# A change to a kernel

A Trainium2 kernel in raw Bass. Each change is traced through the code before it is run; then its result is given, and at the end why.

## The inputs

From the reference program:

~~~python
D_MODEL = 2048
BATCH = 1
SEQ = 256
DEPTH = 2
MIX_WIDTH = D_MODEL
N_MIXERS = 4
GROUP_WIDTH = MIX_WIDTH // N_MIXERS
FN_HEADS = 4
FN_HEAD_DIM = GROUP_WIDTH // FN_HEADS
S5_GROUP_CH = 16
S5_GROUPS = GROUP_WIDTH // S5_GROUP_CH
S5_STATE = 64
HEAD_DIM = 128
ATT_HEADS = GROUP_WIDTH // HEAD_DIM
KV_HEADS = ATT_HEADS // 2
Q_BLOCK = 128
GRID_W = 64
ROPE_THETA = 10000.0
AXIS_ROT_DIM = HEAD_DIM // 2
RW_HEAD_DIM = 64
RW_HEADS = GROUP_WIDTH // RW_HEAD_DIM
RW_DECAY_LORA = 32
RW_AICL_LORA = 32
RW_GATE_LORA = 96
RW_GN_EPS = 64e-5
PEER_HEADS = 8
PEER_KEY_DIM = 128
PEER_HALF = PEER_KEY_DIM // 2
PEER_N_KEYS = 128
PEER_EXPERTS = PEER_N_KEYS * PEER_N_KEYS
PEER_TOPK = 16
PEER_CHUNK = 128
NORM_EPS = 1e-6
COL_SIZES = (GROUP_WIDTH, GROUP_WIDTH, ATT_HEADS * HEAD_DIM, KV_HEADS * HEAD_DIM,
             KV_HEADS * HEAD_DIM, GROUP_WIDTH, GROUP_WIDTH, GROUP_WIDTH, GROUP_WIDTH)
PROJ_WIDTH = sum(COL_SIZES)
kernel_name = 'hymba_style_hybrid_encoder_peer'
~~~

The reference program's inputs, by name, type and shape:

~~~text
x: float32 [1, 256, 2048]
norm_mix: float32 [2, 2048]
w_in: float32 [2, 2048, 4096]
fourier_w: float32 [2, 512, 512]
s5_lam_re: float32 [2, 2, 32, 64]
s5_lam_im: float32 [2, 2, 32, 64]
s5_log_step: float32 [2, 2, 32]
s5_b_re: float32 [2, 2, 32, 64, 16]
s5_b_im: float32 [2, 2, 32, 64, 16]
s5_c_re: float32 [2, 2, 32, 16, 64]
s5_c_im: float32 [2, 2, 32, 16, 64]
s5_d: float32 [2, 32, 16]
s5_w_glu: float32 [2, 512, 512]
attn_q_norm: float32 [2, 128]
attn_k_norm: float32 [2, 128]
rwkv_mu: float32 [2, 4, 2, 512]
rwkv_w0: float32 [2, 2, 512]
rwkv_w1: float32 [2, 2, 512, 32]
rwkv_w2: float32 [2, 2, 32, 512]
rwkv_a0: float32 [2, 2, 512]
rwkv_a1: float32 [2, 2, 512, 32]
rwkv_a2: float32 [2, 2, 32, 512]
rwkv_g1: float32 [2, 512, 96]
rwkv_g2: float32 [2, 96, 512]
rwkv_k_k: float32 [2, 512]
rwkv_k_a: float32 [2, 512]
rwkv_r_k: float32 [2, 8, 64]
rwkv_ln_w: float32 [2, 512]
rwkv_ln_b: float32 [2, 512]
branch_norm: float32 [2, 2048]
w_out: float32 [2, 2048, 2048]
norm_ffn: float32 [2, 2048]
peer_w_query: float32 [2, 2048, 1024]
peer_sub_keys: float32 [2, 8, 2, 128, 64]
peer_u: float32 [2, 16384, 2048]
peer_v: float32 [2, 16384, 2048]
~~~

## The kernel

This version passes the check below. Parts that the changes do not touch are left out, as marked.

~~~python
import math
from contextlib import ExitStack
import numpy as np
import concourse.bass as bass
from concourse import mybir
P = 128
F32 = mybir.dt.float32
U32 = mybir.dt.uint32
ALU = mybir.AluOpType
ACT = mybir.ActivationFunctionType
AX = mybir.AxisListType
DEPTH, SEQ, D = 2, 256, 2048
TB = SEQ // P
KT = D // P
GW = 512
GT = GW // P
# ... lines 17 to 19 left out
HEAD = 128
# ... lines 21 to 23 left out
NCH = SEQ // CH
CPB = P // CH
RH = 64
PEER_H, KEYS, TOPK = 8, 128, 16
EXPERTS = KEYS * KEYS
WRING = 3
TILES = KEYS
# ... lines 31 to 33 left out
DENSE = SEQ - SET * SETS
# ... lines 35 to 46 left out
ROWS = {}
# ... lines 48 to 50 left out
NROWS = sum(n for _, n in ROWS.values())
assert NROWS <= P
MIX_TABLES = ("rot", "cos", "sin", "dft_ch", "dft_seq")
def constants(mixing):
# ... lines 55 to 57 left out
    half = HEAD // 2
# ... lines 59 to 84 left out
    where, at = {}, 0
# ... lines 86 to 88 left out
    return np.concatenate([np.asarray(v, np.float64) for v in parts.values()], 1).astype(np.float32), where
class Steps:
    def __init__(self, engine, own):
        self.engine, self.own, self.count = engine, own, {}
    def __call__(self, instruction, sem=None, wait=True):
        sem = self.own if sem is None else sem
        instruction.then_inc(sem, 1)
        self.count[sem.name] = self.count.get(sem.name, 0) + 1
        if wait:
            self.engine.wait_ge(sem, self.count[sem.name])
def build(nc, t, out):
    _, where = constants(False)
    whole = ExitStack()
    with whole:
        first_sem = []
        def sem(name):
            s = whole.enter_context(nc.semaphore(name))
            first_sem.append(s)
            return s
        def sb(stack, name, shape, dt=F32):
            return stack.enter_context(nc.sbuf_tensor(name, shape, dt))
        def ps(stack, name, shape, dt=F32):
            return stack.enter_context(nc.psum_tensor(name, shape, dt))
        x = sb(whole, "x", [P, TB, D])
        consts = sb(whole, "consts", [P, where["eps_gn"][1]])
        cols = sb(whole, "cols", [P, NROWS + 96])
        pcol = cols[:, 0:NROWS]
        mus = sb(whole, "mus", [P, 16])
        layer_base = sb(whole, "layer_base", [P, 1])
        def c(name, a=None, b=None):
            lo, hi = where[name]
            return consts[:, lo if a is None else lo + a:hi if b is None else lo + b]
# ... lines 121 to 150 stand in the diff
            out_w = {"place": arena[:, 0:8192].rearrange("p (i k n) -> p i k n", i=PLACES, k=GT),
                     "in": [sem(f"out_w_in{i}") for i in range(PLACES)], "used": sem("out_w_used")}
            rwkv(nc, t, layer, sem, bank, c, col, x, mus, rwT, ycT, arena, out_w, low, first)
            KB = 1024
            W = nc.alloc_sbuf_tensor_at("ex_W", [P, TILES, DENSE], F32, offset=low)
            sb(rw, "under_W", [P, (low + 80 * KB - nc.sbuf_base) // 4])
            at = lambda name, shape, kb: nc.alloc_sbuf_tensor_at(name, shape, F32, offset=low + kb * KB)
            query = {"w": at("query_w", [P, WRING, KT, P], 16), "skT": at("skT", [P, PEER_H, KEYS], 4),
                     "sk": at("rt_sk", [P, PEER_H, 2, KEYS // 2], 0), "squares": at("rt_squares", [P, GW], 8),
# ... lines 160 to 166 stand in the diff
                def _(sp):
# ... lines 168 to 179 stand in the diff
PARTS = 4
PARTS_BEFORE = 12
PARTS_BATCH = 5
TURN_BANKS = (5, 4, 3, 2, 1, 0)
EL = 16
# ... lines 185 to 198 left out
    V, kq, sk = nc.vector, first["kq"], first["sk"]
# ... lines 200 to 204 left out
    V, kd = nc.vector, first["kd"]
# ... lines 206 to 208 left out
def prepare_keys(nc, do, col, first, i):
    V, kk, kb = nc.vector, first["kk"], first["kb"]
# ... lines 211 to 214 left out
def prepare_decays(nc, do, first, i):
    V, dec, D1, Pc, Pe, pend = nc.vector, decay(first, i), first["D1"], first["Pc"], first["Pe"], first["pend"]
# ... lines 217 to 226 left out
    do(V.reciprocal(first["IP"][:], Pc[:]), wait=False)
# ... lines 228 to 231 left out
def prepare_pairs(nc, do, first, i):
    V, AR, kk = nc.vector, first["AR"][:, i % 2], first["kk"]
    s2 = lambda a: a.rearrange("p (b s) -> p b s", b=TB)
    for d in range(2):
        do(V.scalar_tensor_tensor(AR[:, d, :, 0, :], s2(first["Pe"][:, d, :]), -1.0, s2(kk[:]), ALU.mult, ALU.mult),
           wait=False)
# ... lines 238 to 248 stand in the diff
                                                                             "turn_out")]
# ... lines 250 to 258 left out
    with ExitStack() as st:
        _, table_at = constants(True)
        tables = sb(st, "mix_tables", [P, 2048])
        def mt(name, a=None, b=None):
            lo, hi = table_at[name]
# ... lines 264 to 271 stand in the diff
        table = sb(st, "s5_table", [P, 2, 2, 1024])
# ... lines 273 to 279 stand in the diff
        bu, yb, pj_bank = bank[:, 0:4, :], bank[:, 4, :], bank[:, 6:8, :]
        bexp = [work[:, i].rearrange("p (q n) -> p q n", q=32) for i in range(2)]
        cexp = [work[:, 2 + i].rearrange("p (q n) -> p q n", q=8) for i in range(2)]
# ... lines 283 to 300 left out
        low, lowg = first["low"], first["lowg"][0:96]
# ... lines 302 to 304 left out
        with nc.Block() as block:
            @block.sync
            def _(sp):
                for n, u in enumerate(PIECES):
                    if n == 2:
                        for i, name in enumerate(("s5_b_re", "s5_b_im")):
                            sp.dma_start(raw[:, i].rearrange("p (q h) -> p q h", q=32),
                                         t[name][layer].rearrange("d (g e) p h -> (e p) (d g) h", e=2)).then_inc(raw_in, 16)
# ... lines 313 to 322 stand in the diff
                        sp.dma_start(tables[:, 0:table_at["dft_seq"][1]], t["mix_tables"]).then_inc(tables_in, 16)
                    if n == left + 1:
                        sp.wait_ge(bu_mm, 16)
                        sp.dma_start(wf, t["fourier_w"][layer].rearrange("(k p) n -> p k n", p=P)).then_inc(w_four_in, 16)
                        sp.wait_ge(table_ready, 8)
                        for d in range(2):
                            sp.dma_start(w1[:, :, 32 * d:32 * d + 32],
                                         t["rwkv_w1"][layer, d].rearrange("(k p) n -> p k n", p=P)).then_inc(w_low_in, 16)
                            sp.dma_start(w1[:, :, 64 + 32 * d:96 + 32 * d],
                                         t["rwkv_a1"][layer, d].rearrange("(k p) n -> p k n", p=P)).then_inc(w_low_in, 16)
                        sp.dma_start(g1, t["rwkv_g1"][layer].rearrange("(k p) n -> p k n", p=P)).then_inc(w_low_in, 16)
                        for d in range(2):
                            sp.dma_start(w2[32 * d:32 * d + 32, :], t["rwkv_w2"][layer, d]).then_inc(up_in, 16)
                            sp.dma_start(w2[64 + 32 * d:96 + 32 * d, :], t["rwkv_a2"][layer, d]).then_inc(up_in, 16)
                        sp.dma_start(g2, t["rwkv_g2"][layer]).then_inc(up_in, 16)
# ... lines 338 to 358 stand in the diff
                        if r == PARTS - 1:
                            mm.then_inc(piece_mm, 1)
# ... lines 361 to 373 left out
                pe.wait_ge(piece_out, 1)
                pe.wait_ge(turn_out, 8)
                def drive(i, half):
                    ct, d = order[i]
                    if i:
                        pe.wait_ge(x_ready, 2 * i - 1 + half)
                    if ct == 2 and d == 0 and half == 0:
                        pe.wait_ge(piece_out, 2)
                    for j in (2 * half, 2 * half + 1):
                        for part in range(2):
                            mm = mmul(bu[:, j, part * SEQ:part * SEQ + SEQ], BT[32 * j:32 * j + 32, part, d * 4 + ct, :],
                                      mixT[32 * j:32 * j + 32, T_B + ct, :], start=(part == 0), stop=True,
                                      skip_group_check=True)
# ... lines 387 to 476 left out
                def up(ip):
                    for u in (2, 3, 0, 1):
                        o, r = begin(), slice(32 * u, 32 * u + 32)
                        for e in range(2):
                            i = 2 * ip + e
                            mm = mmul(o[:, e * SEQ:e * SEQ + SEQ], w2[r, i * P:i * P + P], low[r, :], start=(e == 0), stop=True,
                                      skip_group_check=True)
# ... lines 484 to 490 left out
                for h_ in range(4):
                    o = begin()
                    for k in range(TB):
                        for b in range(TB):
                            at = k * 256 + b * P
# ... lines 496 to 529 left out
                for a, n in ((0, 2), (2, 1)):
                    o = begin()
                    for g in range(n):
                        for k in range(GT):
                            mm = mmul(o[:, g * SEQ:g * SEQ + SEQ], c("ones"), four(sq[a + g])[:, k, :],
                                      start=(g == 0 and k == 0), stop=(k == GT - 1), skip_group_check=True)
                    end(mm)
                parts(PARTS * left + 2 * PARTS + 1, 3)
            @block.scalar
# ... lines 539 to 548 stand in the diff
                        u = PIECES[n]
                        dst = mixT[:, 2 * u:2 * u + 2] if u < 8 else rwT[:, 2 * u - 16:2 * u - 14]
                        do(A.copy(dst, pj_bank[:, n % 2, :].rearrange("p (m s) -> p m s", m=2)), piece_out)
# ... lines 552 to 589 left out
                for h_ in range(4):
                    for b in range(TB):
                        i = 2 * h_ + b
                        do(A.activation(Pr[:, h_, b, :], S[:, h_, b, :], ACT.Exp, scale=SCALE,
                                        bias=st8[:, 1, i:i + 1], accum_out=st8[:, 2, i:i + 1]), exps_ready, wait=False)
# ... lines 595 to 602 left out
                def gates(ip):
                    for u in (2, 3, 0, 1):
# ... lines 605 to 607 left out
                        for e in range(2):
                            i, src, last = 2 * ip + e, o[:, e * SEQ:e * SEQ + SEQ], unit_out if e else None
                            if u >= 2:
                                do(A.activation(rate(first, i)[:, d], src.rearrange("p (n k) -> p n k", n=4), ACT.Sigmoid,
                                                bias=col("a0", 4 * d + i)), last)
# ... lines 613 to 638 left out
            def _(pool):
                do = Steps(pool, pool_own)
                G = nc.gpsimd
                pool.wait_ge(factor_ready, 2)
                for i, (ct, d) in enumerate(order):
                    q0 = d * 16 + ct * 4
                    lo = lambda k: factor[:, 0, k, q0:q0 + 4].unsqueeze(2).to_broadcast([P, 4, EL, EL])
                    hi = lambda k: factor[:, 1, k, q0:q0 + 4].unsqueeze(3).to_broadcast([P, 4, EL, EL])
                    q4 = lambda a: a.rearrange("p (j m n) -> p j m n", j=4, m=EL)
                    if i == 1:
                        pool.wait_ge(c_ready, 1)
                    if i >= 2:
                        pool.wait_ge(x_ready, 2 * (i - 1))
                    Tc, Ts = q4(table[:, i % 2, 0]), q4(table[:, i % 2, 1])
                    do(G.tensor_tensor(Tc, lo(0), hi(0), ALU.mult), wait=False)
                    do(G.tensor_tensor(q4(tmp[:]), lo(1), hi(1), ALU.mult))
                    do(G.tensor_tensor(Tc, Tc, q4(tmp[:]), ALU.subtract))
                    do(G.tensor_tensor(Ts, lo(1), hi(0), ALU.mult), wait=False)
                    do(G.tensor_tensor(q4(tmp[:]), lo(0), hi(1), ALU.mult))
                    do(G.tensor_tensor(Ts, Ts, q4(tmp[:]), ALU.add), table_ready)
            @block.vector
# ... lines 660 to 681 stand in the diff
                    do(V.memset(factor[:, f, 1, :, 0:1], 0.0), cols_ready, wait=False)
                mu = col("mu", 0, 32).rearrange("p (i s g) -> p i s g", i=4, s=2)
                m4 = mus[:].rearrange("p (i g) -> p i g", i=4)
                do(V.tensor_tensor(m4, mu[:, :, 0, :], mu[:, :, 1, :], ALU.add))
                do(V.tensor_scalar(mus[:], mus[:], -1.0, 1.0, ALU.mult, ALU.add), wait=False)
# ... lines 687 to 851 left out
    V, src = nc.vector, rwT[:, 4 * kind + i, :]
# ... lines 853 to 877 left out
        mm = nc.tensor.matmul(bank[:, out_bank(n) + b, :], ycT[:, br * GT + k, b * P:b * P + P],
                              out_w["place"][:, i % PLACES, k, :], start=(br == (2 if n else 0) and k == 0),
                              stop=(br == 3 and k == GT - 1), skip_group_check=True)
    if last == TB * GT:
        mm.then_inc(out_w["used"], 1)
def rwkv(nc, t, layer, sem, bank, c, col, x, mus, rwT, ycT, arena, out_w, base, first):
# ... lines 884 to 888 left out
    def at(events, i, name):
        return i * len(events) + events.index(name) + 1
    kq_ready, kq_mm, root_out, prepared = [sem("rw_" + n) for n in ("kq", "kq_mm", "kk_root", "prepared")]
    pe_ev, act_ev, dve_ev = sem("rw_pe"), sem("rw_act"), sem("rw_dve")
    state_mm, out_mm, state_ready, y_ready = sem("rw_state_mm"), sem("rw_out_mm"), sem("rw_state"), sem("rw_y_ready")
    branch_own, branches_ready = sem("rw_branch_own"), sem("rw_branches")
    stat_mm, root_ready, sqd_ready = sem("rw_stat_mm"), sem("rw_root"), sem("rw_sqd")
    dve_own, act_own, sq_d_ready = sem("rw_dve_own"), sem("rw_act_own"), sem("rw_sq_d")
# ... lines 897 to 907 left out
    diag = spare[:].rearrange("p a s -> p (a s)").rearrange("p (d n k) -> p d n k", d=2, n=NCH)
    sr, sk, sv, kk, kq, kd, kb, Pc, IP = [first[n] for n in ("sr", "sk", "sv", "kk", "kq", "kd", "kb", "Pc", "IP")]
# ... lines 910 to 927 left out
    with nc.Block() as block:
        @block.sync
        def _(sp):
            for m in range(CHUNKS):
                u, br = divmod(m, 2)
                if m >= 4:
                    sp.wait_ge(chunk_used, m - 3)
                sp.dma_start(chunk[m % 4], t["w_out"][layer][br * GW:(br + 1) * GW, unit_cols(u)]
                             .rearrange("(k p) n -> p k n", p=P)).then_inc(chunk_in[m % 4], 16)
            sp.wait_ge(pe_ev, at(PE_EV, GT - 1, "gh1"))
            for i in range(EARLY + PLACES):
                out_piece(nc, t, layer, out_w, sp, i)
# ... lines 940 to 1134 left out
        def _(pool):
            do = Steps(pool, branch_own)
            G = nc.gpsimd
            for g in range(3):
                four = ycT[:, 4 * g:4 * g + 4, :]
                do(G.tensor_tensor(four, four, rstd[:, g, :].unsqueeze(1).to_broadcast([P, 4, SEQ]), ALU.mult))
                do(G.tensor_tensor(four, four, col("branch", 4 * g, 4).unsqueeze(2).to_broadcast([P, 4, SEQ]), ALU.mult),
                   branches_ready)
        @block.scalar
        def _(act):
            do = Steps(act, act_own)
            A = nc.scalar
# ... lines 1147 to 1238 left out
                        do(V.tensor_tensor(mats["W"][:, d], mats["NT"][:, d],
                                           c("ident").unsqueeze(1).to_broadcast([P, 4, P]), ALU.add), wait=False)
# ... lines 1241 to 1255 left out
                        do(V.tensor_tensor(jk(mats["W"], d), bank[:, (0 if name == "w4" else 4) + d, :],
                                           jk(mats["W"], d), ALU.add), dve_ev, wait=False)
# ... lines 1258 to 1330 left out
        mm = nc.tensor.matmul(bank[:, h % 2, 0:SEQ], query["w"][:, h % WRING, k, :], hT[k // 4][:, k % 4, :], start=(k == 0),
                              stop=(k == KT - 1), skip_group_check=True)
    return mm
def route(nc, t, layer, sem, sb, bank, c, col, x, ycT, hT, query, out_w):
    small_in, x_added, turn_mm = sem("rt_small_in"), sem("rt_x"), sem("rt_turn_mm")
    sums_ready, sum_ready, rms_ready = sem("rt_sums"), sem("rt_sum"), sem("rt_rms")
    hT_ready, sk_mm, sk_out = sem("rt_hT"), sem("rt_sk_mm"), sem("rt_sk_out")
    dve_own, act_own = sem("rt_dve"), sem("rt_act")
    with ExitStack() as st:
        sk, skT, rms, squares = query["sk"], query["skT"], query["rms"], query["squares"]
        ssq = sb(st, "rt_ssq", [P, 2, 4])
        with nc.Block() as block:
            @block.sync
            def _(sp):
                sp.dma_start(sk[:], t["peer_sub_keys"][layer].rearrange("h e k d -> k h e d")).then_inc(small_in, 16)
                for i in range(EARLY + PLACES, len(OUT_PIECES)):
                    out_piece(nc, t, layer, out_w, sp, i)
                for h in range(WRING):
                    query_piece(nc, t, layer, query, sp, h)
            @block.tensor
            def _(pe):
                tr = nc.tensor.transpose
                def turn(g):
                    pe.wait_ge(x_added, 2 * g + 2)
                    a = 6 if g == 3 else out_bank(g)
                    for b in range(TB):
                        for k in range(4):
                            mm = tr(bank[:, a + b, k * P:k * P + P], x[:, b, (4 * g + k) * P:(4 * g + k + 1) * P], c("ident"))
                    mm.then_inc(turn_mm, 1)
                for i in range(EARLY, len(OUT_PIECES)):
                    if i == len(OUT_PIECES) - 2:
                        pe.wait_ge(small_in, 16)
                        pe.wait_ge(x_added, 2)
                        for h in range(PEER_H):
                            mm = tr(bank[:, 6 + h // 4, h % 4 * P:h % 4 * P + P], sk[:, h].rearrange("p e d -> p (e d)"),
                                    c("ident"))
                        mm.then_inc(sk_mm, 1)
                    if i == len(OUT_PIECES) - 1:
                        pe.wait_ge(sk_out, 2)
                        turn(0)
                        turn(1)
                    out_products(nc, out_w, bank, pe, ycT, i, 0, TB * GT)
                turn(2)
                pe.wait_ge(query["w_in"][0], 16)
                pe.wait_ge(hT_ready, 2)
                query_products(nc, query, bank, hT, 0, 0, 8)
                turn(3)
                pe.wait_ge(hT_ready, 3)
                query_products(nc, query, bank, hT, 0, 8, 12)
            @block.scalar
            def _(act):
                do = Steps(act, act_own)
                A = nc.scalar
                for g in range(4):
                    if g == 2:
                        act.wait_ge(sk_mm, 1)
                        for i in range(2):
                            do(A.copy(skT[:, 4 * i:4 * i + 4].rearrange("p h k -> p (h k)"), bank[:, 6 + i, :]), sk_out)
                    for b in range(TB):
                        act.wait_ge(x_added, 2 * g + b + 1)
                        do(A.activation(squares[:], x[:, b, g * GW:(g + 1) * GW], ACT.Square,
                                        accum_out=ssq[:, b, g:g + 1]), sums_ready)
                act.wait_ge(sum_ready, 1)
                do(A.activation(rms[:, 1], rms[:, 0], ACT.Sqrt, scale=1.0 / D, bias=c("eps")), rms_ready)
            @block.vector
            def _(dve):
                do = Steps(dve, dve_own)
                V = nc.vector
                def turned(g):
                    dve.wait_ge(turn_mm, g + 1)
                    a = 6 if g == 3 else out_bank(g)
                    do(V.tensor_tensor(hT[g].rearrange("p k (b s) -> p b k s", b=TB),
                                       bank[:, a:a + 2, :].rearrange("p b (k s) -> p b k s", k=4),
                                       col("norm_ffn", 4 * g, 4).unsqueeze(1).unsqueeze(3).to_broadcast([P, TB, 4, P]),
                                       ALU.mult), hT_ready)
                for g in range(4):
                    if g == 3:
                        turned(0)
                        turned(1)
                    dve.wait_ge(out_w["used"], block_done(g))
                    for b in range(TB):
                        xs = x[:, b, g * GW:(g + 1) * GW]
                        do(V.tensor_tensor(xs, bank[:, out_bank(g) + b, :], xs, ALU.add), x_added)
                turned(2)
                turned(3)
                dve.wait_ge(sums_ready, 8)
                do(V.tensor_reduce(rms[:, 0], ssq[:], AX.X, ALU.add), sum_ready)
                dve.wait_ge(rms_ready, 1)
                do(V.reciprocal(rms[:, 2], rms[:, 1]))
# ... lines 1420 to 1424 left out
    return sum(16 if i >= rows_ahead(0) else 32 for i in range(n % RING, n + 1, RING))
# ... lines 1426 to 1432 stand in the diff
    best_ready, exp_ready, picks_ready, picks_mm, picks_out = [sem("ex_" + n) for n in ("best", "exp", "picks", "picks_mm",
# ... lines 1434 to 1437 left out
                                                                                          "gelu", "sums")]
# ... lines 1439 to 1444 stand in the diff
        score = at("score", [P, TB * PEER_H, 2, KEYS], 40)
        ring = sb(st, "ex_tile", [P, SLOTS, KT * P])
        place = sb(st, "ex_row", [P, RING, D])
        h_wide = sb(st, "ex_h_wide", [P, D])
        four = sb(st, "ex_four", [P, 4, P])
        scratch = nc.sbuf_base
# ... lines 1451 to 1479 left out
        with nc.Block() as block:
            @block.sync
            def _(sp):
                def u_tile(i, slot, free):
                    if free is not None:
                        sp.wait_ge(tile_mm, free)
                    sp.dma_start(ring[:, slot, :], t["peer_uT"][layer, i].rearrange("p k e -> p (k e)"))\
                        .then_inc(tile_in[slot], 16)
                for h in range(WRING, PEER_H):
                    sp.wait_ge(q_mm, h - WRING + 1)
                    query_piece(nc, t, layer, query, sp, h)
                sp.dma_start(cols[:], t["cols"][layer + 1]).then_inc(cols_in, 16)
                whole_laps = TILES // SLOTS
                for i in range(SLOTS):
                    u_tile(i, i, None)
                with sp.Fori(1, whole_laps) as lap:
                    for e in range(SLOTS):
# ... lines 1497 to 1502 stand in the diff
                    s, table, step = n // (2 * STEPS), n // STEPS % 2, n % STEPS
                    if n >= RING:
                        pool.wait_ge(place_free, n - RING + 1)
                    if n >= rows_ahead(0):
                        nc.gpsimd.indirect_dma_start(
                            out=place[:, n % RING, :], out_offset=None, in_=whole_rows[table][:, :],
                            in_offset=bass.IndirectOffsetOnAxis(ap=rows[:, s, 2, step:step + 1], axis=0))\
                            .then_inc(row_in[n % RING], 16)
                        return
                    for half in range(2):
                        nc.gpsimd.indirect_dma_start(
# ... lines 1514 to 1516 left out
                            .then_inc(row_in[n % RING], 16)
                def v_tile(j):
# ... lines 1519 to 1522 left out
                    nc.gpsimd.indirect_dma_start(
                        out=ring[:, slot, :], out_offset=None, in_=whole_rows[1][:, :],
                        in_offset=bass.IndirectOffsetOnAxis(ap=wanted[:, j:j + 1], axis=0),
                        bounds_check=DEPTH * EXPERTS - 1, oob_is_err=False).then_inc(v_in[slot], 16)
# ... lines 1527 to 1534 left out
            def _(pe):
                mmul, tr = nc.tensor.matmul, nc.tensor.transpose
# ... lines 1537 to 1620 left out
                for j in range(TILES):
                    i = TILES + j
                    pe.wait_ge(v_in[i % SLOTS], layer * (16 * ((TILES - 1 - j % SLOTS) // SLOTS + 1)) + 16 * (j // SLOTS + 1))
# ... lines 1624 to 1629 left out
                    for m in range(KT):
# ... lines 1631 to 1633 left out
                        mm = mmul(bank[:, at_, lo:lo + DENSE], ring[:, i % SLOTS, m * P:m * P + P], W[:, j, :],
                                  start=(j == 0 and m % 3 == 0), stop=(j == TILES - 1), skip_group_check=True)
                        if j == TILES - 1 and (m % 3 == 2 or m == KT - 1):
                            mm.then_inc(out_mm, 1)
                    if j < TILES - 1:
# ... lines 1639 to 1654 stand in the diff
                def scores_out(h):
                    act.wait_ge(score_mm, h + 1)
                    for b in range(TB):
                        A.activation(score[:, b * PEER_H + h], bank[:, 2:4, b * P:b * P + P], ACT.Copy,
                                     scale=query["rms"][:, 2, b:b + 1]).then_inc(score_out, 1)
# ... lines 1660 to 1665 left out
                def tile(j):
# ... lines 1667 to 1669 left out
                    if n:
                        if j >= FIRST + 2:
                            act.wait_ge(tile_times, j - FIRST - 1)
                        last = A.activation(act_w[:, j % 2, 0:n], a[:, 0:n], ACT.Gelu)
                    if n < DENSE:
                        last = A.activation(W[:, j, n:DENSE], a[:, n:DENSE], ACT.Gelu)
                    last.then_inc(tile_out, 1)
# ... lines 1677 to 1694 left out
                for j in range(TILES):
# ... lines 1696 to 1705 left out
                    if 0 <= g < GROUPS:
                        act.wait_ge(gates_mm, g + 1)
                        src = bank[:, G_BANKS[g % len(G_BANKS)], :].rearrange("p (c e) -> p e c", c=GROUP)
                        A.copy(W[:, j:TILES, GROUP * g:GROUP * g + GROUP], src[:, j:TILES, :]).then_inc(gates_put, 1)
# ... lines 1710 to 1722 left out
                for i in range(6):
                    act.wait_ge(out_mm, i + 1)
# ... lines 1725 to 1730 stand in the diff
                V = nc.vector
                def top16(values, out_v, out_i):
                    rest = left[:, 0:values.shape[-1]]
# ... lines 1734 to 1829 left out
                    do(V.tensor_copy(wide[:, b, :], query["rms"][:, 2, b:b + 1].to_broadcast([P, P])),
                       rms_wide if b else None, wait=False)
# ... lines 1832 to 1858 left out
                for j in range(FIRST, TILES):
# ... lines 1860 to 1870 left out
                    V.tensor_tensor(W[:, j, 0:n], W[:, j, 0:n], act_w[:, j % 2, 0:n], ALU.mult).then_inc(tile_times, 1)
# ... lines 1872 to 1879 left out
                for n in range(served(TILES - 1), ROWS_IN):
# ... lines 1881 to 1883 left out
                        fold_add(1, (n - FOLD_1_AT) // 2)
# ... lines 1885 to 1899 stand in the diff
        "branch_norm", "w_out", "norm_ffn", "peer_w_query", "peer_sub_keys", "peer_u", "peer_v"]
_SMALL = ["norm_mix", "norm_ffn", "rwkv_mu", "rwkv_w0", "rwkv_a0", "rwkv_k_k", "rwkv_k_a", "rwkv_r_k", "rwkv_ln_w",
          "rwkv_ln_b", "branch_norm", "s5_d", "attn_q_norm", "attn_k_norm", "s5_lam_re", "s5_lam_im", "s5_log_step"]
def columns(inputs):
    small = [np.asarray(inputs[n], np.float32) for n in _SMALL]
# ... lines 1905 to 1911 left out
def kernel(**inputs):
# ... lines 1913 to 1915 left out
    arrays = {f"in_{n}": np.ascontiguousarray(inputs[n]) for n in _INS if n not in _SMALL}
# ... lines 1917 to 1922 stand in the diff
    build(nc, t, out)
    r = run_bass_kernel_spmd(nc, [arrays], core_ids=[0])
    return r.results[0]["out_x"]
~~~

## The check

Each version is built for the chip and then run in the instruction-level simulator with its race detector on. The run must end, and the outputs must be finite and agree with the reference within bounds. A version can fail by a data race, a semaphore race, a deadlock, NaN or inf, wrong values, a read of memory that it has not written, or a refusal by the build. The simulator fills memory that was never written with NaN and refuses most reads of bytes that still belong to an earlier tile.

## Change 1, to the kernel above

~~~diff
--- before.py
+++ after.py
@@ -121,30 +121,22 @@
         def col(name, i=0, n=1):
             at = ROWS[name][0] + i
             return pcol[:, at:at + n]
-        loaded, base_set, stored, cols_in = sem("loaded"), sem("base_set"), sem("stored"), sem("cols_in")
-        with nc.Block() as block:
-            @block.sync
-            def _(sp):
-                sp.dma_start(consts[:], t["consts"]).then_inc(loaded, 16)
-                sp.dma_start(cols[:], t["cols"][0]).then_inc(cols_in, 16)
-                sp.dma_start(x[:], t["x"][0].rearrange("(b p) d -> p b d", p=P)).then_inc(loaded, 16)
-                sp.wait_ge(loaded, 32)
-            @block.vector
-            def _(dve):
-                dve.memset(layer_base[:], 0.0).then_inc(base_set, 1)
-                dve.wait_ge(base_set, 1)
+        cols_in = sem("cols_in")
+        low = -(-nc.sbuf_base // 32) * 32 + 16 * SEQ * 4
+        nx = next_layer(nc, low)
+        open_layer(nc, t, sem, ps, c, col, x, consts, cols, layer_base, cols_in, nx)
         row_in = [sem(f"row_in{i}") for i in range(RING)]
         v_in = [sem(f"v_in{i}") for i in range(SLOTS)]
         kept = len(first_sem)
         with nc.Fori(0, DEPTH) as layer:
             rw = ExitStack()
             ycT = sb(rw, "ycT", [P, 16, SEQ])
-            low = nc.sbuf_base
+            assert low == nc.sbuf_base
             rwT = sb(rw, "rwT", [P, 16, SEQ])
             mix = ExitStack()
             mixT = sb(mix, "mixT", [P, 16, SEQ])
             first = first_group(nc, low)
-            mixers(nc, t, layer, sem, sb, ps, c, col, x, pcol, mus, mixT, rwT, ycT, cols, cols_in, first)
+            mixers(nc, t, layer, sem, sb, ps, c, col, x, pcol, mus, mixT, rwT, ycT, cols, cols_in, first, nx)
             mix.close()
             arena = nc.alloc_sbuf_tensor_at("arena", [P, 9 * 1024], F32, offset=low + 40 * 1024)
             bank = ps(rw, "bank", [P, 8, 512])
@@ -160,7 +152,7 @@
                      "rms": sb(rw, "rms", [P, 3, TB]), "w_in": [sem(f"query_in{i}") for i in range(WRING)]}
             hT = [ycT[:, 4 * g:4 * g + 4] for g in range(4)]
             route(nc, t, layer, sem, sb, bank, c, col, x, ycT, hT, query, out_w)
-            experts(nc, t, layer, sem, sb, bank, c, x, hT, query, W, low, layer_base, row_in, v_in, cols, cols_in)
+            experts(nc, t, layer, sem, sb, bank, c, col, x, hT, query, W, low, layer_base, row_in, v_in, cols, cols_in, out, nx)
             rw.close()
             with nc.Block() as block:
                 @block.sync
@@ -168,12 +160,92 @@
                     numbers = [s.num for s in first_sem[kept:]]
                     assert numbers == list(range(numbers[0], numbers[0] + len(numbers)))
                     sp.sem_clear(range(numbers[0], numbers[-1] + 1))
+def next_layer(nc, low):
+    at = lambda name, shape, kb: nc.alloc_sbuf_tensor_at("nx_" + name, [P] + shape, F32, offset=low + kb * 1024)
+    return {"diag": at("diag", [TB, P], 40), "ssq": at("ssq", [TB, 4], 42), "rms": at("rms", [TB, 2], 43),
+            "squares": at("squares", [TB, 2, 1024], 16), "hT": at("hT", [KT, SEQ], 48), "piece": at("piece", [2, KT, PW], 64)}
+NX_BANKS = ((6, 7, 2, 3), (4, 5, 0, 1))
+NX_ON_ACT = (1, 2)
+def load_first_pieces(nc, t, layer, nx, engine, pieces_in):
+    for n in range(2):
+        engine.dma_start(nx["piece"][:, n], t["w_first"][layer, n]).then_inc(pieces_in, 16)
+def square_half(nc, nx, x, b, half):
+    return nc.scalar.activation(nx["squares"][:, b, half, :], x[:, b, half * 1024:half * 1024 + 1024], ACT.Square,
+                                accum_out=nx["ssq"][:, b, half:half + 1])
+def sum_halves(nc, nx, b):
+    return nc.vector.tensor_tensor(nx["ssq"][:, b, 2:3], nx["ssq"][:, b, 0:1], nx["ssq"][:, b, 1:2], ALU.add)
+def root(nc, nx, c, b):
+    return nc.scalar.activation(nx["rms"][:, b, 0:1], nx["ssq"][:, b, 2:3], ACT.Sqrt, scale=1.0 / D, bias=c("eps"))
+def diagonal(nc, nx, do, c, b, ready):
+    do(nc.vector.reciprocal(nx["rms"][:, b, 1:2], nx["rms"][:, b, 0:1]))
+    do(nc.vector.tensor_scalar(nx["diag"][:, b, :], c("ident"), nx["rms"][:, b, 1:2], None, ALU.mult), ready, wait=False)
+def turn_normed(nc, nx, bank, x, b, done):
+    for g in range(4):
+        for k in range(4):
+            mm = nc.tensor.matmul(bank[:, NX_BANKS[b][g], k * P:k * P + P], x[:, b, (4 * g + k) * P:(4 * g + k + 1) * P],
+                                  nx["diag"][:, b, :], start=(k == 0), stop=True, skip_group_check=True)
+        mm.then_inc(done, 1)
+def gain_on_dve(nc, nx, bank, col, b, g):
+    return nc.vector.tensor_tensor(nx["hT"][:, 4 * g:4 * g + 4, b * P:b * P + P],
+                                   bank[:, NX_BANKS[b][g], :].rearrange("p (k s) -> p k s", k=4),
+                                   col("norm_mix", 4 * g, 4).unsqueeze(2).to_broadcast([P, 4, P]), ALU.mult)
+def gain_on_act(nc, nx, bank, col, b, g):
+    for k in range(4):
+        last = nc.scalar.activation(nx["hT"][:, 4 * g + k, b * P:b * P + P], bank[:, NX_BANKS[b][g], k * P:k * P + P],
+                                    ACT.Copy, scale=col("norm_mix", 4 * g + k))
+    return last
+def open_layer(nc, t, sem, ps, c, col, x, consts, cols, layer_base, cols_in, nx):
+    x_in = [sem(f"op_x_in{b}") for b in range(TB)]
+    consts_in, pieces_in, base_set = sem("op_consts_in"), sem("op_pieces_in"), sem("op_base")
+    squared, summed, rooted, diag_ready = [sem("op_" + n) for n in ("squared", "summed", "rooted", "diag")]
+    turned, dve_own = sem("op_turned"), sem("op_dve")
+    with ExitStack() as st:
+        bank = ps(st, "op_bank", [P, 8, 512])
         with nc.Block() as block:
             @block.sync
             def _(sp):
-                sp.dma_start(out[0].rearrange("(b p) d -> p b d", p=P), x[:]).then_inc(stored, 16)
-                sp.wait_ge(cols_in, 16 * (DEPTH + 1))
-                sp.wait_ge(stored, 16)
+                for b in range(TB):
+                    sp.dma_start(x[:, b, :], t["x"][0, b * P:b * P + P, :]).then_inc(x_in[b], 16)
+                    if b == 0:
+                        sp.dma_start(consts[:], t["consts"]).then_inc(consts_in, 16)
+                sp.dma_start(cols[:], t["cols"][0]).then_inc(cols_in, 16)
+                load_first_pieces(nc, t, 0, nx, sp, pieces_in)
+                sp.wait_ge(pieces_in, 32)
+            @block.tensor
+            def _(pe):
+                for b in range(TB):
+                    pe.wait_ge(diag_ready, b + 1)
+                    turn_normed(nc, nx, bank, x, b, turned)
+            @block.scalar
+            def _(act):
+                act.wait_ge(consts_in, 16)
+                nc.scalar.activation(nx["ssq"][:, 0, 3:4], c("eps"), ACT.Sqrt)
+                for b in range(TB):
+                    act.wait_ge(x_in[b], 16)
+                    for half in range(2):
+                        square_half(nc, nx, x, b, half).then_inc(squared, 1)
+                    act.wait_ge(summed, b + 1)
+                    root(nc, nx, c, b).then_inc(rooted, 1)
+                act.wait_ge(cols_in, 16)
+                for g in NX_ON_ACT:
+                    act.wait_ge(turned, 4 + g + 1)
+                    gain_on_act(nc, nx, bank, col, 1, g)
+            @block.vector
+            def _(dve):
+                do = Steps(dve, dve_own)
+                dve.memset(layer_base[:], 0.0).then_inc(base_set, 1)
+                for b in range(TB):
+                    dve.wait_ge(squared, 2 * b + 2)
+                    do(sum_halves(nc, nx, b), summed)
+                    dve.wait_ge(rooted, b + 1)
+                    diagonal(nc, nx, do, c, b, diag_ready)
+                dve.wait_ge(cols_in, 16)
+                for b in range(TB):
+                    for g in range(4):
+                        if b == 0 or g not in NX_ON_ACT:
+                            dve.wait_ge(turned, 4 * b + g + 1)
+                            do(gain_on_dve(nc, nx, bank, col, b, g), wait=False)
+                dve.wait_ge(base_set, 1)
 PW = 256
 PIECES = [T_B // 2, T_B // 2 + 1] + list(range(T_B // 2)) + list(range(T_B // 2 + 2, T_R // 2)) \
     + [T_RZ // 2, T_RZ // 2 + 1] + list(range(T_R // 2, T_RZ // 2))
@@ -238,11 +310,10 @@
         do(V.tensor_tensor(AR[:, d, :, 1, :], s2(first["Pc"][:, d, :]), s2(first["sr"][:]), ALU.mult), wait=False)
     do(V.tensor_tensor(first["KH"][:], first["kd"][:], first["IP"][:], ALU.mult), wait=False)
     do(V.tensor_tensor(first["BH"][:], first["kb"][:], first["IP"][:], ALU.mult), wait=False)
-def mixers(nc, t, layer, sem, sb, ps, c, col, x, pcol, mus, mixT, rwT, ycT, cols, cols_in, first):
+def mixers(nc, t, layer, sem, sb, ps, c, col, x, pcol, mus, mixT, rwT, ycT, cols, cols_in, first, nx):
     piece_in = [sem(f"pj_piece_in{i}") for i in range(2)]
     cols_ready, tables_in = sem("pj_cols_ready"), sem("mix_tables_in")
-    h_ready, hT_mm, hT_ready = sem("pj_h_ready"), sem("pj_hT_mm"), sem("pj_hT_ready")
-    rms_ready, piece_mm, piece_out = sem("pj_rms"), sem("pj_mm"), sem("pj_out")
+    piece_mm, piece_out = sem("pj_mm"), sem("pj_out")
     s5_act, s5_arg, pool_own = sem("pj_s5_act"), sem("pj_s5_arg"), sem("pj_pool")
     dve_own, act_own = sem("pj_dve"), sem("pj_act")
     raw_in, wglu_in, exp_ready, turn_mm, turn_out = [sem("s5_" + n) for n in ("raw_in", "wglu_in", "exp", "turn_mm",
@@ -264,8 +335,8 @@
             return tables[:, lo if a is None else lo + a:hi if b is None else lo + b]
         h = sb(st, "pj_h", [P, D])
         wglu = h[:].rearrange("p (k n) -> p k n", k=GT)
-        hT = sb(st, "pj_hT", [P, KT, SEQ])
-        piece = sb(st, "pj_piece", [P, 2, KT, PW])
+        hT, _ = nx["hT"], sb(st, "pj_hT", [P, KT, SEQ])
+        piece, _ = nx["piece"], sb(st, "pj_piece", [P, 2, KT, PW])
         work = sb(st, "s5_work", [P, 6, 1024])
         BT = sb(st, "s5_BT", [P, 2, 8, P])
         CT = sb(st, "s5_CT", [P, 2, 8, P])
@@ -273,7 +344,6 @@
         tmp = sb(st, "s5_tmp", [P, 1024])
         factor = sb(st, "s5_factor", [P, 2, 2, 32, EL])
         v = sb(st, "s5_v", [P, 24, 32])
-        ssq = sb(st, "pj_ssq", [P, 8])
         raw = table[:, 1].rearrange("p a (b n) -> p (a b) n", b=2)
         y = ycT[:, 4:8, :]
         bank = ps(st, "pj_bank", [P, 8, 512])
@@ -313,10 +383,10 @@
                         for i, name in enumerate(("s5_c_re", "s5_c_im")):
                             sp.dma_start(raw[:, 2 + i].rearrange("p (q n) -> p q n", q=8),
                                          t[name][layer].rearrange("d (q g) h p -> (g h) (d q) p", q=GT)).then_inc(raw_in, 16)
-                        sp.wait_ge(hT_mm, 8)
                         sp.dma_start(wglu, t["s5_w_glu"][layer].rearrange("(k p) n -> p k n", p=P)).then_inc(wglu_in, 16)
-                    if n >= 2:
-                        sp.wait_ge(piece_mm, n - 1)
+                    if n < 2:
+                        continue
+                    sp.wait_ge(piece_mm, n - 1)
                     sp.dma_start(piece[:, n % 2], t["w_in"][layer][:, u * PW:(u + 1) * PW]
                                  .rearrange("(k p) n -> p k n", p=P)).then_inc(piece_in[n % 2], 16)
                     if n == 6:
@@ -338,21 +408,13 @@
             @block.tensor
             def _(pe):
                 mmul, tr = nc.tensor.matmul, nc.tensor.transpose
-                for b in range(TB):
-                    pe.wait_ge(h_ready, b + 1)
-                    for k in range(KT):
-                        mm = tr(bank[:, 4 * b + k // 4, k % 4 * P:k % 4 * P + P], h[:, k * P:k * P + P], c("ident"))
-                        if k % 4 == 3:
-                            mm.then_inc(hT_mm, 1)
-                pe.wait_ge(hT_ready, 8)
                 def parts(first, count):
                     for part in range(first, min(first + count, PARTS * len(PIECES))):
                         n, r = divmod(part, PARTS)
                         m, kh = divmod(r, 2)
-                        if r == 0:
-                            pe.wait_ge(piece_in[n % 2], 16 * (n // 2 + 1))
-                            if n >= 2:
-                                pe.wait_ge(piece_out, n - 1)
+                        if r == 0 and n >= 2:
+                            pe.wait_ge(piece_in[n % 2], 16 * (n // 2))
+                            pe.wait_ge(piece_out, n - 1)
                         for k in range(8 * kh, 8 * kh + 8):
                             mm = mmul(pj_bank[:, n % 2, m * SEQ:m * SEQ + SEQ], piece[:, n % 2, k, m * P:m * P + P],
                                       hT[:, k, :], start=(m == 0 and k == 0), stop=(k == KT - 1), skip_group_check=True)
@@ -539,10 +601,6 @@
             def _(act):
                 do = Steps(act, act_own)
                 A = nc.scalar
-                for b in range(TB):
-                    do(A.activation(work[:, 0:2, :].rearrange("p a n -> p (a n)"), x[:, b, :], ACT.Square,
-                                    accum_out=ssq[:, b:b + 1]))
-                    do(A.activation(ssq[:, 2 + b:3 + b], ssq[:, b:b + 1], ACT.Sqrt, scale=1.0 / D, bias=c("eps")), rms_ready)
                 def pieces(first, last):
                     for n in range(first, last):
                         act.wait_ge(piece_mm, n + 1)
@@ -660,22 +718,7 @@
             def _(dve):
                 do = Steps(dve, dve_own)
                 V = nc.vector
-                for b in range(TB):
-                    dve.wait_ge(rms_ready, b + 1)
-                    do(V.reciprocal(ssq[:, 4 + b:5 + b], ssq[:, 2 + b:3 + b]))
-                    if b:
-                        dve.wait_ge(hT_mm, 4)
-                    do(V.tensor_scalar(h[:], x[:, b, :], ssq[:, 4 + b:5 + b], None, ALU.mult), h_ready)
-                    if b == 0:
-                        dve.wait_ge(cols_in, layer * 16 + 16)
-                        do(V.tensor_copy(v[:, 0:3], cols[:, NROWS:NROWS + 96].rearrange("p (a b) -> p a b", a=3)), cols_ready)
-                for b in range(TB):
-                    for q in range(4):
-                        dve.wait_ge(hT_mm, 4 * b + q + 1)
-                        do(V.tensor_tensor(hT[:, 4 * q:4 * q + 4, b * P:b * P + P],
-                                           bank[:, 4 * b + q, :].rearrange("p (k s) -> p k s", k=4),
-                                           col("norm_mix", 4 * q, 4).unsqueeze(2).to_broadcast([P, 4, P]), ALU.mult),
-                           hT_ready, wait=False)
+                do(V.tensor_copy(v[:, 0:3], cols[:, NROWS:NROWS + 96].rearrange("p (a b) -> p a b", a=3)), cols_ready)
                 do(V.tensor_copy(v[:, 23], v[:, 2]), s5_arg)
                 for f in range(2):
                     do(V.memset(factor[:, f, 0, :, 0:1], 1.0), wait=False)
@@ -1426,7 +1469,7 @@
 def served(j):
     gated = min(max(j - FIRST + 1, 0), GROUPS)
     return BEFORE + gated + max(j - FIRST - GROUPS + 1, 0) * 3 // 4
-def experts(nc, t, layer, sem, sb, bank, c, x, hT, query, W, low, layer_base, row_in, v_in, cols, cols_in):
+def experts(nc, t, layer, sem, sb, bank, c, col, x, hT, query, W, low, layer_base, row_in, v_in, cols, cols_in, out, nx):
     q_mm, q_out, score_mm, score_out = [sem("ex_" + n) for n in ("q_mm", "q_out", "score_mm", "score_out")]
     rms_wide, rms_mm, h_scaled = sem("ex_rms_wide"), sem("ex_rms_mm"), sem("ex_h_scaled")
     tile_in, tile_mm, tile_out = [sem(f"ex_tile_in{i}") for i in range(SLOTS)], sem("ex_tile_mm"), sem("ex_tile_out")
@@ -1439,6 +1482,8 @@
     index_ready = sem("ex_index")
     wide_mm, wide_out, fold_mm, fold_added = [sem("ex_" + n) for n in ("wide_mm", "wide_out", "fold_mm", "fold_added")]
     out_mm, out_out, back_mm, x_added, dve_own = [sem("ex_" + n) for n in ("out_mm", "out_out", "back_mm", "x_added", "dve")]
+    pieces_in, stored, squared, summed = [sem("nx_" + n) for n in ("pieces_in", "stored", "squared", "summed")]
+    rooted, diag_ready, turned = [sem("nx_" + n) for n in ("rooted", "diag", "turned")]
     with ExitStack() as st:
         at = lambda name, shape, kb, dt=F32: nc.alloc_sbuf_tensor_at(name, shape, dt, offset=int(low + kb * 1024))
         qT, wide = at("ex_qT", [P, 2, SEQ], 10), at("ex_rms_w", [P, TB, P], 12)
@@ -1497,6 +1542,13 @@
                         u_tile(lap * SLOTS + e, e, lap * SLOTS + (e + 1 - SLOTS))
                 for i in range(whole_laps * SLOTS, TILES):
                     u_tile(i, i % SLOTS, i + 1 - SLOTS)
+                sp.wait_ge(out_mm, 6)
+                load_first_pieces(nc, t, layer + 1, nx, sp, pieces_in)
+                for b in range(TB):
+                    sp.wait_ge(x_added, 4 * b + 4)
+                    sp.dma_start(out[0, b * P:b * P + P, :], x[:, b, :]).then_inc(stored, 16)
+                sp.wait_ge(pieces_in, 32)
+                sp.wait_ge(stored, 32)
             @block.gpsimd
             def _(pool):
                 def gather(n):
@@ -1639,16 +1691,20 @@
                         mm.then_inc(tile_mm, 1)
                 for n in range(4):
                     fold(2, n)
+                pe.wait_ge(out_out, 6)
                 for n in range(2 * 4):
-                    g, b = divmod(n, 2)
+                    b, g = divmod(n, 4)
                     count = min(P, DENSE - b * P)
-                    pe.wait_ge(out_out, max((4 * g + 3) // 3, n % 6 if n < 6 else 0) + 1)
                     if n >= 6:
                         pe.wait_ge(x_added, n - 5)
                     for k in range(4):
                         mm = tr(bank[0:count, OUT_BANKS[n % 6], k * P:k * P + P], outT[:, 4 * g + k, b * P:b * P + count],
                                 c("ident"))
                     mm.then_inc(back_mm, 1)
+                for b in range(TB):
+                    pe.wait_ge(x_added, 4 * b + 4)
+                    pe.wait_ge(diag_ready, b + 1)
+                    turn_normed(nc, nx, bank, x, b, turned)
             @block.scalar
             def _(act):
                 A = nc.scalar
@@ -1725,6 +1781,22 @@
                     n = min(3, KT - 3 * i)
                     A.copy(outT[:, 3 * i:3 * i + n, :].rearrange("p a s -> p (a s)"), bank[:, OUT_BANKS[i], 0:n * DENSE])\
                         .then_inc(out_out, 1)
+                def squares(b, half):
+                    act.wait_ge(x_added, 4 * b + 2 * half + 2)
+                    square_half(nc, nx, x, b, half).then_inc(squared, 1)
+                A.activation(nx["ssq"][:, 0, 3:4], c("eps"), ACT.Sqrt)
+                squares(0, 0)
+                squares(0, 1)
+                squares(1, 0)
+                act.wait_ge(summed, 1)
+                root(nc, nx, c, 0).then_inc(rooted, 1)
+                squares(1, 1)
+                act.wait_ge(summed, 2)
+                root(nc, nx, c, 1).then_inc(rooted, 1)
+                act.wait_ge(cols_in, layer * 16 + 32)
+                for g in NX_ON_ACT:
+                    act.wait_ge(turned, 4 + g + 1)
+                    gain_on_act(nc, nx, bank, col, 1, g)
             @block.vector
             def _(dve):
                 do = Steps(dve, dve_own)
@@ -1885,15 +1957,32 @@
                     serve(n)
                 for n in range(4):
                     fold_add(2, n)
-                for n in range(2 * 4):
-                    g, b = divmod(n, 2)
+                def x_add(n):
+                    b, g = divmod(n, 4)
                     count = min(P, DENSE - b * P)
                     dve.wait_ge(back_mm, n + 1)
                     xs = x[0:count, b, g * GW:g * GW + GW]
                     V.tensor_tensor(xs, bank[0:count, OUT_BANKS[n % 6], :], xs, ALU.add).then_inc(x_added, 1)
-                V.tensor_scalar(layer_base[:], layer_base[:], float(EXPERTS), None, ALU.add).then_inc(x_added, 1)
-                dve.wait_ge(x_added, 2 * 4 + 1)
+                do(V.tensor_scalar(layer_base[:], layer_base[:], float(EXPERTS), None, ALU.add), wait=False)
                 dve.wait_ge(fold_added, 4 * SETS)
+                for n in range(6):
+                    x_add(n)
+                dve.wait_ge(squared, 2)
+                do(sum_halves(nc, nx, 0), summed, wait=False)
+                x_add(6)
+                x_add(7)
+                dve.wait_ge(rooted, 1)
+                diagonal(nc, nx, do, c, 0, diag_ready)
+                dve.wait_ge(squared, 4)
+                do(sum_halves(nc, nx, 1), summed, wait=False)
+                dve.wait_ge(rooted, 2)
+                diagonal(nc, nx, do, c, 1, diag_ready)
+                dve.wait_ge(cols_in, layer * 16 + 32)
+                for b in range(TB):
+                    for g in range(4):
+                        if b == 0 or g not in NX_ON_ACT:
+                            dve.wait_ge(turned, 4 * b + g + 1)
+                            do(gain_on_dve(nc, nx, bank, col, b, g), wait=False)
 _INS = ["x", "norm_mix", "w_in", "fourier_w", "s5_lam_re", "s5_lam_im", "s5_log_step", "s5_b_re", "s5_b_im", "s5_c_re",
         "s5_c_im", "s5_d", "s5_w_glu", "attn_q_norm", "attn_k_norm", "rwkv_mu", "rwkv_w0", "rwkv_w1", "rwkv_w2", "rwkv_a0",
         "rwkv_a1", "rwkv_a2", "rwkv_g1", "rwkv_g2", "rwkv_k_k", "rwkv_k_a", "rwkv_r_k", "rwkv_ln_w", "rwkv_ln_b",
@@ -1917,6 +2006,12 @@
     arrays["in_cols"] = columns(inputs)
     u = np.asarray(inputs["peer_u"]).reshape(DEPTH, TILES, KEYS, KT, P)
     arrays["in_peer_uT"] = np.ascontiguousarray(u.transpose(0, 1, 4, 3, 2))
+    first = np.zeros((DEPTH + 1, 2, P, KT, PW), np.float32)
+    for a in range(DEPTH):
+        for n in range(2):
+            w = np.asarray(inputs["w_in"][a])[:, PIECES[n] * PW:(PIECES[n] + 1) * PW]
+            first[a, n] = w.reshape(KT, P, PW).transpose(1, 0, 2)
+    arrays["in_w_first"] = first
     arrays["in_consts"], arrays["in_mix_tables"] = constants(False)[0], constants(True)[0]
     t = {n[3:]: nc.dram_tensor(n, a.shape, mybir.dt.from_np(a.dtype), kind="ExternalInput").ap() for n, a in arrays.items()}
     out = nc.dram_tensor("out_x", (1, SEQ, D), F32, kind="ExternalOutput").ap()
~~~

### Trace

1. The hunks, in order.
- `build`: the opening block becomes `open_layer`. `low` is computed ahead and asserted. The final store block goes.
- `next_layer`: fixed SBUF tensors at `low` + 40, 42, 43, 16, 48 and 64 KiB (`diag`, `ssq`, `rms`, `squares`, `hT`, `piece`). Helpers use banks `NX_BANKS`.
- `open_layer`: loads `x`, `consts`, `cols`, two pieces; norms and turns layer 0; semaphores `op_*`.
- `mixers`: `hT` and `piece` are now `nx`'s. The norm code and `h_ready`, `hT_mm`, `hT_ready`, `rms_ready` go. Pieces 0 and 1 are not loaded; the `piece_in` wait becomes `16 * (n // 2)`.
- `experts`: SP loads next pieces and stores `x`. The back-transposes become `b, g = divmod(n, 4)`. PE, ACT and DVE norm the next layer; semaphores `nx_*`.
- Host: `in_w_first` of shape `(DEPTH + 1, 2, P, KT, PW)`.

2. Addresses. `ycT` is 16·256·4 = 16 KiB, so `low` matches if `ycT` starts at the 32-byte-rounded base. In `mixers`: `rwT` 0–16 KiB, `mixT` 16–32, `tables` 32–40, `h` 40–48, `pj_hT` 48–64, `pj_piece` 64–96. `nx_hT` (16 KiB at 48) and `nx_piece` (2·16·256·4 = 32 KiB at 64) cover the two placeholders exactly. `diag` (1 KiB), `ssq` and `rms` lie inside `h`; `squares` (16 KiB at 16) lies over `mixT`. Both are dead once `mixers` starts. Lines 250 to 258 and `first_group` are left out.

3. Do `nx` writes in `experts` hit live data? `W` starts at `low` and `under_W` reserves up to 80 KiB, so `ring` begins at 80 KiB. `nx_piece` covers 64–96 KiB: the top of `W` and 16 KiB of `ring`. The last readers of both are the v-tile matmuls, whose sixth `out_mm` fires at `j == TILES - 1`, `m == KT - 1`. The load sits behind `sp.wait_ge(out_mm, 6)`, and the Trainium skill's TensorE page states that matmuls complete in program order. `squares`, `diag` and `hT` writes follow `x_added`, which follows `back_mm`, `out_out` 6 and `out_mm` 6. The addresses of `outT` and the fold buffers are left out.

4. The warm-up `A.activation(nx["ssq"][:, 0, 3:4], c("eps"), ACT.Sqrt)` writes inside `W` at 42 KiB + 12 bytes. It follows `act.wait_ge(out_mm, 6)`, so `W` is dead at that address. Nothing reads column 3, since `sum_halves` touches columns 0 to 2 only. In `open_layer` it follows `consts_in` 16.

5. `open_layer` by hand. For b = 0: ACT waits `x_in[0]` 16 and `squared` reaches 2. DVE sums and `summed` is 1. `root` gives `rooted` 1, then the reciprocal runs with its own wait, and `diag_ready` is 1. PE writes banks 6, 7, 2, 3 (`turned` 1–4). For b = 1 the counts are 4, 2, 2, 2, with banks 4, 5, 0, 1 (`turned` 5–8). PE's read of `x[:, b]` is ordered by `x_in[b]` → `squared` → `diag_ready`. DVE reads `ident` after `rooted`, which follows `consts_in`. ACT reads banks 5 and 0 at `turned` 6 and 7 while PE writes later banks, and DVE reads 4 and 1: no shared bank.

6. `turn_normed` flags and values. Each group has `start=(k == 0)` into disjoint 128-column slices. The Trainium skill's PSUM page gives this idiom: the first matmul clears the bank's bits and the later ones overwrite. The product is `x[:, b, slice].T @ diag`, that is x[s, d]·rstd[s] at partition d, column s, and the gain is `col("norm_mix", 4g + k)` per partition. This equals the removed path. `gain_on_act` uses `ACT.Copy` with a one-column SBUF scale and a PSUM input. The ScalarE page allows per-partition scale pointers.

7. Waits that went with the removed `mixers` blocks. `cols_in` is now met in the previous block (16 in `open_layer`, `layer * 16 + 32` in `experts`: 32, then 48, after one increment per layer). `sp.wait_ge(hT_mm, 8)` guarded `h`, and no instruction now uses `h` before `wglu`. `pe.wait_ge(hT_ready, 8)` is replaced by the block boundary. The last gains carry `wait=False` or no semaphore, so their completion rests on the block's exit. The Trainium skill does not say what that exit does; this stays open as a risk. `piece_in`: n = 2 is the first DMA on slot 0 and the wait is 16; n = 3 waits 16; n = 4 waits 32. The overwrite of slot 0 at n = 2 waits `piece_mm` 1.

8. Back-transposes. n = 0..3 are b = 0, n = 4..7 are b = 1, and `x_added` counts 1..8. All wait `out_out` 6. n = 6 and 7 reuse `OUT_BANKS[0]` and `[1]` after `x_added` 1 and 2. `squares(b, half)` waits 2, 4, 6, 8, matching groups `2·half`, `2·half + 1`. Rows of block 1 beyond `count` get `fold_add`. `dve.wait_ge(fold_added, 4 * SETS)` now precedes every `x_add`, so `x_added` also covers them.

9. Banks in `turn_normed` inside `experts`. b = 0 writes 6, 7, 2, 3 after `x_added` 4 and `diag_ready` 1. `diagonal(…, 0, …)` is issued after `x_add(7)`, and its reciprocal is waited on, but `x_added` 5–8 is not explicitly awaited for b = 0. `OUT_BANKS` is left out. With `OUT_BANKS` 0..5, n = 4..7 use banks 4, 5, 0, 1, which is exactly `NX_BANKS[1]`; b = 0 then takes banks read at n = 2, 3 (`x_added` 3, 4) and banks 6, 7, which are outside `OUT_BANKS`. b = 1 waits `x_added` 8.

10. Same-engine neighbours on DVE. `sum_halves` is issued with `wait=False`, and its only reader is ACT behind `summed`. The `layer_base` add is read in the next layer. `diag` is read by PE behind `diag_ready`. Is there a cycle? DVE waits `squared` 2 after `x_add(5)`; ACT needs `x_added` 4, which is met. ACT's `squares(1, 0)` needs 6, then `summed` 1 arrives. `x_add(6)` and `x_add(7)` need `back_mm` 7 and 8, which PE issues before any `diag_ready` wait. `squared` 4 needs `x_added` 8, which is met before DVE waits on it. No cycle forms.

11. The store. `out` is written in both layers. Each block waits `x_added` 4b + 4, and `sp.wait_ge(stored, 32)` ends before the next layer writes `x` or `out`. `stored` and `pieces_in` each take two DMAs and are waited only at the full 32, so no partial count passes. All `nx_*` semaphores are created after `kept` and cleared. At layer 1, `w_first[2]` is the zero slab, in bounds, and `cols[2]` was already loaded by the printed line. An all-finite extra norm results and is unused.

12. Weighing. No printed line shows a certain fault. The possible faults, in order: an overlap of `nx_piece` (64–96 KiB) or `squares` with `outT` or fold buffers at unseen addresses; the block-exit dependence of step 7; an alignment miss at `assert low == nc.sbuf_base`. The riskiest new access is the piece load over `W` and `ring`, closed by `sp.wait_ge(out_mm, 6)`. The forecast is a pass.

Verdict before the run: it passes the check (chance of passing: 66 in 100).

### Result

The version passed the check. It also gave the right result on a Trainium2 chip.

## Why change 1 passed

A near version read memory that it had not written, or went out of bounds:

~~~text
RuntimeError: Attempt to read data for sbuf tensor pj_piece (id: 48) accessed memory that's potentially conflicting with
  - nx_piece_54 (line 163, 
~~~

From that version to this one:

~~~diff
--- before.py
+++ after.py
@@ -124,5 +124,6 @@
         cols_in = sem("cols_in")
         low = -(-nc.sbuf_base // 32) * 32 + 16 * SEQ * 4
-        open_layer(nc, t, sem, ps, c, col, x, consts, cols, layer_base, cols_in, low)
+        nx = next_layer(nc, low)
+        open_layer(nc, t, sem, ps, c, col, x, consts, cols, layer_base, cols_in, nx)
         row_in = [sem(f"row_in{i}") for i in range(RING)]
         v_in = [sem(f"v_in{i}") for i in range(SLOTS)]
@@ -136,5 +137,5 @@
             mixT = sb(mix, "mixT", [P, 16, SEQ])
             first = first_group(nc, low)
-            mixers(nc, t, layer, sem, sb, ps, c, col, x, pcol, mus, mixT, rwT, ycT, cols, cols_in, first)
+            mixers(nc, t, layer, sem, sb, ps, c, col, x, pcol, mus, mixT, rwT, ycT, cols, cols_in, first, nx)
             mix.close()
             arena = nc.alloc_sbuf_tensor_at("arena", [P, 9 * 1024], F32, offset=low + 40 * 1024)
@@ -152,5 +153,5 @@
             hT = [ycT[:, 4 * g:4 * g + 4] for g in range(4)]
             route(nc, t, layer, sem, sb, bank, c, col, x, ycT, hT, query, out_w)
-            experts(nc, t, layer, sem, sb, bank, c, col, x, hT, query, W, low, layer_base, row_in, v_in, cols, cols_in, out)
+            experts(nc, t, layer, sem, sb, bank, c, col, x, hT, query, W, low, layer_base, row_in, v_in, cols, cols_in, out, nx)
             rw.close()
             with nc.Block() as block:
@@ -194,10 +195,9 @@
                                     ACT.Copy, scale=col("norm_mix", 4 * g + k))
     return last
-def open_layer(nc, t, sem, ps, c, col, x, consts, cols, layer_base, cols_in, low):
+def open_layer(nc, t, sem, ps, c, col, x, consts, cols, layer_base, cols_in, nx):
     x_in = [sem(f"op_x_in{b}") for b in range(TB)]
     consts_in, pieces_in, base_set = sem("op_consts_in"), sem("op_pieces_in"), sem("op_base")
     squared, summed, rooted, diag_ready = [sem("op_" + n) for n in ("squared", "summed", "rooted", "diag")]
     turned, dve_own = sem("op_turned"), sem("op_dve")
-    nx = next_layer(nc, low)
     with ExitStack() as st:
         bank = ps(st, "op_bank", [P, 8, 512])
@@ -311,5 +311,5 @@
     do(V.tensor_tensor(first["KH"][:], first["kd"][:], first["IP"][:], ALU.mult), wait=False)
     do(V.tensor_tensor(first["BH"][:], first["kb"][:], first["IP"][:], ALU.mult), wait=False)
-def mixers(nc, t, layer, sem, sb, ps, c, col, x, pcol, mus, mixT, rwT, ycT, cols, cols_in, first):
+def mixers(nc, t, layer, sem, sb, ps, c, col, x, pcol, mus, mixT, rwT, ycT, cols, cols_in, first, nx):
     piece_in = [sem(f"pj_piece_in{i}") for i in range(2)]
     cols_ready, tables_in = sem("pj_cols_ready"), sem("mix_tables_in")
@@ -336,6 +336,6 @@
         h = sb(st, "pj_h", [P, D])
         wglu = h[:].rearrange("p (k n) -> p k n", k=GT)
-        hT = sb(st, "pj_hT", [P, KT, SEQ])
-        piece = sb(st, "pj_piece", [P, 2, KT, PW])
+        hT, _ = nx["hT"], sb(st, "pj_hT", [P, KT, SEQ])
+        piece, _ = nx["piece"], sb(st, "pj_piece", [P, 2, KT, PW])
         work = sb(st, "s5_work", [P, 6, 1024])
         BT = sb(st, "s5_BT", [P, 2, 8, P])
@@ -1470,5 +1470,5 @@
     gated = min(max(j - FIRST + 1, 0), GROUPS)
     return BEFORE + gated + max(j - FIRST - GROUPS + 1, 0) * 3 // 4
-def experts(nc, t, layer, sem, sb, bank, c, col, x, hT, query, W, low, layer_base, row_in, v_in, cols, cols_in, out):
+def experts(nc, t, layer, sem, sb, bank, c, col, x, hT, query, W, low, layer_base, row_in, v_in, cols, cols_in, out, nx):
     q_mm, q_out, score_mm, score_out = [sem("ex_" + n) for n in ("q_mm", "q_out", "score_mm", "score_out")]
     rms_wide, rms_mm, h_scaled = sem("ex_rms_wide"), sem("ex_rms_mm"), sem("ex_h_scaled")
@@ -1485,5 +1485,4 @@
     pieces_in, stored, squared, summed = [sem("nx_" + n) for n in ("pieces_in", "stored", "squared", "summed")]
     rooted, diag_ready, turned = [sem("nx_" + n) for n in ("rooted", "diag", "turned")]
-    nx = next_layer(nc, low)
     with ExitStack() as st:
         at = lambda name, shape, kb, dt=F32: nc.alloc_sbuf_tensor_at(name, shape, dt, offset=int(low + kb * 1024))
~~~

The easiest place to break is the hand-over of `hT` and the first two weight pieces. `open_layer` and `experts` write them, and `mixers` reads them with no load of its own: `if n < 2: continue`.

In the near version the addresses agreed, but the names did not. `load_first_pieces` wrote `nx_piece` at `low` + 64 KiB, while `mixers` read `piece = sb(st, "pj_piece", [P, 2, KT, PW])`, which no instruction had written for n = 0 and 1. The message names that pair: a read of `pj_piece` in conflict with `nx_piece_54`. The rule inferred from the message and from the check's text is that, for most reads, bytes must be read through the tensor that last wrote them. In the earlier passing kernel, SP's own DMA into `pj_piece` protected that read.

Here `piece, _ = nx["piece"], sb(st, "pj_piece", ...)` makes the reader use the written tensor; the `sb` call only reserves space. The `hT` line does the same; its separate failure is not run. The single `nx = next_layer(nc, low)` in `build` gives `open_layer`, `mixers` and `experts` one handle, whereas the near version allocated one set each in `open_layer` and `experts`.

The load over `W` is held by `sp.wait_ge(out_mm, 6)`. The near version on a chip is not run.

The trace in hindsight. Steps 2, 3 and 10 carried the forecast: matching addresses, `sp.wait_ge(out_mm, 6)`, no cycle. The risk the near run exposes went unexamined: step 2 compared addresses and never asked under which tensor name the bytes are written and read.

One detail is false by the printed code. Step 3's "`ring` begins at 80 KiB" skipped the 24 bytes per partition of `rms`, which `sb(rw, "rms", [P, 3, TB])` places at 80 KiB right after `under_W`. So `ring` starts above that, and `nx_piece` also covers `rms`, whose readers step 3 did not trace. Step 9 rested on a guessed `OUT_BANKS`; step 2 on unseen `first_group`; step 8 on unseen `fold_add`.

The pass settles the three doubts of step 12 for these inputs: no overlap with `outT` was reported, the block exit covered the last gains, and `assert low == nc.sbuf_base` held.

To carry over. When a change moves the writes of an SBUF buffer into an earlier phase through a tensor placed at a fixed address, check that the later reader uses that same tensor handle and that it is allocated once; the simulator refused a read at an equal address under a second name, although it let a second name merely reserve the space.
